# A change to a kernel

A Trainium2 kernel in raw Bass. Each change is traced through the code before it is run; then its result is given, and at the end why.

## The inputs

From the reference program:

~~~python
D_MODEL = 1024
BATCH = 1
SEQ = 512
DEPTH = 1
SSM_HEADS = 16
SSM_HEAD_DIM = 64
SSM_WIDTH = SSM_HEADS * SSM_HEAD_DIM
SSM_GROUPS = 2
SSM_STATE = 128
CONV_WIDTH = 4
CHUNK = 128
CONV_DIM = SSM_WIDTH + 2 * SSM_GROUPS * SSM_STATE
ATT_HEADS = 16
ATT_HEAD_DIM = 64
ATT_WIDTH = ATT_HEADS * ATT_HEAD_DIM
Q_BLOCK = 128
MIX_WIDTH = SSM_WIDTH + ATT_WIDTH
D_FF = 4 * D_MODEL
SPLITS = [SSM_WIDTH,
          SSM_WIDTH + CONV_DIM,
          SSM_WIDTH + CONV_DIM + SSM_HEADS,
          SSM_WIDTH + CONV_DIM + SSM_HEADS + ATT_WIDTH,
          SSM_WIDTH + CONV_DIM + SSM_HEADS + 2 * ATT_WIDTH,
          SSM_WIDTH + CONV_DIM + SSM_HEADS + 3 * ATT_WIDTH]
IN_COLS = SPLITS[-1] + ATT_HEADS
DEEPNORM_ALPHA = (2.0 * DEPTH) ** 0.25
DEEPNORM_BETA = (8.0 * DEPTH) ** -0.25
LN_EPS = 1e-5
RMS_EPS = 1e-5
CHUNK_2 = 64
N_PREV_CHUNKS = 8
BAND = N_PREV_CHUNKS + 1
D_MIX = D_MODEL
HEAD_DIM = 64
ATTN_WIDTH = D_MIX // 2
N_ATTN_HEADS = ATTN_WIDTH // HEAD_DIM
CONV_K = 3
def setup_inputs(seed=0):
    out = dict(first_inputs(seed))
    for name, value in second_inputs(seed + 1).items():
        if name != "x":
            out[name + "_2"] = value
    return out
def setup_inputs(seed=0):
    import zlib
    import numpy as np
    out = dict(_drawn_inputs(seed))
    spreads = {}
    factors = {'b_ada': 2.808,
     'conv_b': 8.0,
     'ssm_norm_w': 2.728,
     'ln1_b': 4.015,
     'ln2_b': 4.179,
     'q_norm_g_2': 8.0,
     'k_norm_g_2': 8.0,
     'rel_bias_2': 8.0}
    for name, (base, spread) in spreads.items():
        noise = np.random.default_rng([zlib.crc32(name.encode()), seed]).standard_normal(out[name].shape)
        drawn = base * np.exp(spread * noise) if base else spread * noise
        out[name] = __import__('jax').numpy.asarray(drawn.astype(out[name].dtype))
    for name, factor in factors.items():
        out[name] = (out[name] * factor).astype(out[name].dtype)
    return out
~~~

## The kernel

This version passes the check below. Parts that the changes do not touch are left out, as marked.

~~~python
from contextlib import ExitStack
import numpy as np
import concourse.bass as bass
from concourse import mybir
F32 = mybir.dt.float32
F32R = mybir.dt.float32r
ALU = mybir.AluOpType
ACT = mybir.ActivationFunctionType
AX = mybir.AxisListType.X
P = 128
S = 512
D = 1024
TB = S // P
# ... lines 14 to 23 left out
ALPHA = 2.0 ** 0.25
LN_EPS, RMS_EPS, EPS2 = 1e-5, 1e-5, 1e-6
FF = 4096
QUARTERS = FF // D
# ... lines 28 to 42 left out
U_FF1 = U_WO2 + 4
QK_UNITS = tuple(range(U_QK, U_QK + 2)) + tuple(range(U_QK1, U_QK1 + 6))
FF_OPS = 11
U_QKV2 = U_FF1 + FF_OPS * QUARTERS
U_CP = U_QKV2 + 6
U_WO3 = U_CP + 4
U_FF2 = U_WO3 + 4
UNITS = U_FF2 + FF_OPS * QUARTERS
FF_SKEW = (FF_OPS - 6) * QUARTERS
# ... lines 52 to 69 left out
OP_M1, OP_M2, OP_M6, OP_M5, OP_M7, OP_M3, OP_M4 = range(4, FF_OPS)
X_BANK, Y_BANK, W_BANK = 6, 4, 2
PRODUCTS = ((OP_M1, X_BANK, True, 0), (OP_M2, W_BANK, True, 1), (OP_M6, X_BANK, False, 2), (OP_M5, Y_BANK, True, 3),
            (OP_M7, X_BANK, False, 0), (OP_M3, Y_BANK, False, 1), (OP_M4, X_BANK, False, 2))
A11, A12A, A12B, A_S2, A_S1, A_S3, A_S4, A22 = range(1, 9)
# ... lines 75 to 82 stand in the diff
LN_ITEMS = [(pair, 4 * half + k) for half in range(2) for pair in range(2) for k in range(4)]
XS_BANKS = (4, 5)
XBC_BANK = (1, 2, 3, 0)
XBC_ORDER = (8, 9, 10, 11, 0, 1, 2, 3, 4, 5, 6, 7)
# ... lines 87 to 104 left out
        self.eng, self.sem, self.n, self.extra = eng, sem, 0, 0
# ... lines 106 to 114 left out
def build(nc, x, c, w_ada, b_ada, w_in, conv_w, conv_b, dt_bias, a_log, d_skip, ssm_norm_w, f_bias,
# ... lines 116 to 118 left out
    with ExitStack() as ctx:
        def sb(name, shape, dt=F32):
            return ctx.enter_context(nc.sbuf_tensor(name, shape, dt))
        def sem(name):
            return ctx.enter_context(nc.semaphore(name))
        bank = [ctx.enter_context(nc.psum_tensor(f"bank{b}", [P, 512], F32)) for b in range(8)]
        raw = sb("raw", [P, 2, 2048])
        w_hi = sb("w_hi", [P, 2, 2048], F32R)
        w_lo = sb("w_lo", [P, 2, 2048], F32R)
        with nc.sbuf_tensor("early", [P, 8192], F32) as early:
# ... lines 129 to 134 left out
        with nc.sbuf_tensor("arena", [P, 22528], F32) as arena:
# ... lines 136 to 141 left out
        def view(at, *dims):
            n = int(np.prod(dims))
            v = arena[:, at:at + n]
            if len(dims) == 2:
                v = v.rearrange("p (a b) -> p a b", a=dims[0])
            elif len(dims) == 3:
                v = v.rearrange("p (a b c) -> p a b c", a=dims[0], b=dims[1])
            return v
# ... lines 150 to 161 left out
        yacc = view(10240, TB, D)
# ... lines 163 to 167 left out
        probT = view(20992, 1280)
        xre = view(0, TB, D)
        x1 = view(14336, TB, D)
# ... lines 171 to 177 stand in the diff
        qkT2 = view(10240, 2, 4, S)
        cp = view(18432, 8, S)
        relt = view(2048, 2, H2, P)
# ... lines 181 to 218 left out
        landed = [sem("landed0"), sem("landed1")]
        dt_hi_made, dt_made, x0_lo = sem("dt_hi_made"), sem("dt_made"), sem("x0_lo")
        z_lo = sem("z_lo")
        w_hi_made, w_lo_made, ticks = sem("w_hi_made"), sem("w_lo_made"), sem("ticks")
# ... lines 223 to 256 left out
        ln_var, ln_rs, ln_made, sum_made = sem("ln_var"), sem("ln_rs"), sem("ln_made"), sem("sum_made")
        band_in = [sem("band_in0"), sem("band_in1")]
        qk_sq, qk_rs, qk_made, q2_t, q2_made = sem("qk_sq"), sem("qk_rs"), sem("qk_made"), sem("q2_t"), sem("q2_made")
        rel_raw, ext_made = sem("rel_raw"), sem("ext_made")
        ext_out, rel_in, rel_made, pool_in = sem("ext_out"), sem("rel_in"), sem("rel_made"), sem("pool_in")
        rel_flip, bias_made = sem("rel_flip"), sem("bias_made")
# ... lines 263 to 269 stand in the diff
        w_out_v = w_out[0].rearrange("(k p) n -> p k n", p=P)
        w_in2_v = w_in_2[0].rearrange("(k p) n -> p k n", p=P)
        w_out2_v = w_out_2[0].rearrange("(k p) n -> p k n", p=P)
        ff_v = [(w_ff_in[0].rearrange("(k p) n -> p k n", p=P), w_ff_out[0].rearrange("(k p) n -> p k n", p=P)),
# ... lines 274 to 290 left out
        def landed_at(u):
            return 16 * (plain(u) // 2 + u % 2 + pairs_loaded(u))
        def slot_landed(u0, i, n):
# ... lines 294 to 306 stand in the diff
            return n if g == 0 and n < 4 else n % 2
        def c_block(n):
            return {READ_M1: (0, 0), READ_M2: (0, 0), READ_M6: (0, 1), READ_M5: (1, 1), READ_M7: (1, 1), READ_M3: (0, 1), READ_M4: (1, 0)}[n]
# ... lines 310 to 338 left out
        def _(sp):
            def load(i, per, u0, src, k, split=True):
                if split and not (isinstance(i, int) and i * per + u0 < 3):
                    sp.wait_ge(w_lo_made, at(i, per, u0 - 1))
                sp.dma_start(raw[:, u0 % 2].rearrange("p (k n) -> p k n", k=k), src).then_inc(landed[u0 % 2], 16)
# ... lines 344 to 350 left out
            def late_ada(n):
                if n < 2:
                    sp.wait_ge(y_mm, 4)
                else:
                    sp.wait_ge(late_sum, n - 1)
                if n in (LATE_FIRST, LATE_FIRST + 1):
                    sp.wait_ge(y_sq, 4)
                    sp.wait_ge(turned, R_SSM + 8)
# ... lines 359 to 361 left out
            def ssd_row(ch):
                if ch >= 2:
                    sp.wait_ge(y_mm, ch - 1)
                else:
                    sp.wait_ge(acs_out, 16)
                sp.dma_start(bc[:, ch % 2], bass.AP(acs_d.tensor, ch * P, [[0, P], [S, 16], [1, P]]))\
                    .then_inc(bc_in[ch % 2], 16)
            def qk_pair(u, p):
                if u >= 3:
                    sp.wait_ge(w_lo_made, u - 1)
                for side, col in enumerate((C_Q, C_K)):
                    sp.dma_start(raw[:, u % 2].rearrange("p (k s n) -> p k s n", k=8, s=2)[:, :, side],
                                 w_in_v[:, :, col + P * p:col + P * p + P]).then_inc(landed[u % 2], 16)
            def prelude():
                sp.wait_ge(cleared, 1)
                sp.dma_start(c_rows[0:KT, :], c.rearrange("a (k p) -> (a k) p", k=KT)).then_inc(c_in, 16)
                for half in range(2):
                    sp.dma_start(ada[:, 0, 4 * half:4 * half + 4], w_ada_v[:, 4 * half:4 * half + 4, 0:512]).then_inc(ada_half[half], 16)
                for n in range(1, 4):
                    sp.dma_start(ada[:, n], w_ada_v[:, :, n * 512:n * 512 + 512]).then_inc(ada_in[n], 16)
                sp.dma_start(xtok, x_v).then_inc(x_in, 16)
                columns(0, 0, U_XBC, w_in_v, C_XBC + P * XBC_ORDER[0])
                sp.wait_ge(cleared, 3)
                sp.dma_start(dt_raw[:, :, 0:16], w_in_v[:, :, C_DT:C_DT + 16]).then_inc(dt_in, 16)
                sp.dma_start(dt_raw[:, :, 32:48], w_in_v[:, :, C_F:C_F + 16]).then_inc(dt_in, 16)
            def fetch(dst, src, k, signal):
                sp.dma_start(dst.rearrange("p (k n) -> p k n", k=k), src).then_inc(signal, 16)
            def feed_forward(u0, g0, w1, w2, b_free):
                for i in range(QUARTERS):
                    u = u0 + FF_OPS * i
                    def up(n):
                        fetch(raw[:, (u0 + n) % 2], w1[:, :, D * i + 256 * n:D * i + 256 * n + 256], 8, landed[(u0 + n) % 2])
                    def down(dst, k, half, signal):
                        fetch(dst, w2[:, 8 * i + 4 * k:8 * i + 4 * k + 4, 512 * half:512 * half + 512], 4, signal)
                    sp.wait_ge(w_lo_made, u - FF_OPS + OP_M7 + 1 if i else u0 - 1)
                    up(0)
                    sp.wait_ge(w_lo_made, u - FF_OPS + OP_M3 + 1 if i else u0)
                    up(1)
                    if i == 0:
# ... lines 401 to 408 stand in the diff
                    down(b21, 1, 0, b_landed[1])
                    for n in (2, 3):
                        sp.wait_ge(w_lo_made, u + n - 1)
                        up(n)
                    for half in range(2):
                        sp.wait_ge(w_lo_made, u + half + 3)
                        down(raw[:, (u0 + half) % 2], half, 1, landed[(u0 + half) % 2])
# ... lines 416 to 436 left out
            sp.dma_start(rel_row[0:H2], rel_bias_2[0][:, 1:NREL]).then_inc(rel_raw, 16)
# ... lines 438 to 458 left out
            for n in (READ_M2, READ_M7, READ_M3):
                pair, half = c_block(n)
                sp.wait_ge(c_read, reads(2 * QUARTERS - 1, n))
                sp.dma_start(out_v[:, 2 * pair:2 * pair + 2, 512 * half:512 * half + 512], x1[:, 2 * pair:2 * pair + 2, 512 * half:512 * half + 512])\
                    .then_inc(out_sent, 16)
            for t in range(2):
                sp.wait_ge(c_read, reads(2 * QUARTERS - 1, READ_M4, t))
                sp.dma_start(out_v[:, 2 + t, 0:512], x1[:, 2 + t, 0:512]).then_inc(out_sent, 16)
            sp.wait_ge(out_sent, 16 * (TB + 1))
        @block.gpsimd
        def _(pool):
# ... lines 470 to 493 left out
            def inv_root(n, src, dst, scale, eps, signal, o=0):
                link(pool.tensor_scalar(st2[:, o:o + n], src, scale, eps, ALU.mult, ALU.add))
                pool.tensor_tensor(dst, st2[:, o:o + n], nhalf[:, 0:n], ALU.pow).then_inc(signal, 1)
# ... lines 497 to 506 left out
            def both_parts(u0):
                pool.wait_ge(landed[u0 % 2], landed_at(u0))
                pool.wait_ge(ticks, 2 * u0 - 2)
# ... lines 510 to 548 left out
            def constant_halves():
# ... lines 550 to 552 left out
                pool.wait_ge(w_lo_made, U_QK)
# ... lines 554 to 560 left out
            def load_row(n, src):
                pool.dma_start(row[:, n], bass.AP(src.tensor, 0, [[0, P], [1, D]])).then_inc(rows_in, 16)
            def relative():
                pool.wait_ge(rel_raw, 16)
                pool.wait_ge(w_lo_made, U_QK1 + 2)
# ... lines 566 to 588 left out
            for part in range(4):
# ... lines 590 to 593 left out
                ins.then_inc(x0_lo if part < 2 else w_lo_made, 1)
# ... lines 595 to 640 left out
            both_parts(U_FF1 + 1)
            pool.memset(yacc, 0.0).then_inc(acc0, 1)
            def ff_lo(u0, i, n):
                u, src = u0 + FF_OPS * i + n, op_source(u0, n)
                pool.wait_ge(w_hi_made, u + 1)
                for part in range(4):
                    cols = slice(512 * part, 512 * part + 512)
                    if part == 3 and n == 0 and i:
                        pool.wait_ge(w_lo_made, u)
                    ins = pool.tensor_tensor(w_lo[:, u % 2, cols], src[:, cols], w_hi[:, u % 2, cols].bitcast(F32), ALU.subtract)
                    if part == 3:
# ... lines 652 to 663 stand in the diff
            load_row(1, ln2_g)
            load_row(2, ln2_b)
            pool.wait_ge(a_lo_made, T_N2 + 4)
            both_parts(U_QKV2 + 1)
# ... lines 668 to 699 left out
            for u in range(U_WO3 + 1, U_FF2 + 2):
                lo(u)
            rms_root(3, EPS2)
            pool.wait_ge(rs_made, 4)
# ... lines 704 to 710 stand in the diff
            def hi(u0, i=0, per=0, late=0):
                act.wait_ge(landed[u0 % 2], landed_at(u0))
                if not (isinstance(i, int) and i * per + u0 < 3):
                    act.wait_ge(ticks, at(i, 2 * per, 2 * u0 - 2 + late))
                act.activation(w_hi[:, u0 % 2], raw[:, u0 % 2], ACT.Copy).then_inc(w_hi_made, 1)
            def turned_hi(r0, buf, k, b, scale, bias=None):
                act.wait_ge(turned, r0 + k + 1)
                if bias is None:
                    act.activation(a_hi[buf][:, k], bank[b][:], ACT.Copy, scale=scale).then_inc(a_hi_made, 1)
                else:
                    act.activation(a_hi[buf][:, k], bank[b][:], ACT.Identity, scale=scale, bias=bias).then_inc(a_hi_made, 1)
            def normalize(turn, t):
                act.wait_ge(ln_shift, 2 * turn + t + 1)
                for part in (slice(0, 512), slice(512, 1024)):
                    act.activation(x1[:, t, part], x1[:, t, part], ACT.Identity, scale=st[:, 8 + t:9 + t], bias=st2[:, 4 + t:5 + t]).then_inc(xhat_made, 1)
            def turned_affine(r0, t0, buf, scale, bias):
                def rest(k):
# ... lines 728 to 730 left out
                    act.activation(tmp[:, k % 2], a_hi[buf][:, k].bitcast(F32), ACT.Identity, scale=-1.0, bias=bias(k)).then_inc(tile_made, 1)
                for k in range(KT):
                    turned_hi(r0, buf, k, k, scale(k), bias(k))
# ... lines 734 to 736 left out
            def affine_items(r0, t0, scale, bias, js):
                def rest(j):
# ... lines 739 to 741 left out
                    act.activation(rest_item(j), a_hi[0][:, k, tokens(pair)].bitcast(F32), ACT.Identity, scale=-1.0, bias=bias(k)).then_inc(tile_made, 1)
                for j in js:
# ... lines 744 to 747 left out
                    act.activation(a_hi[0][:, k, tokens(pair)], turned_item(pair, k), ACT.Identity, scale=scale(k), bias=bias(k)).then_inc(a_hi_made, 1)
                    rest(j)
            def read_rows(u0, s, dst, scale=None, ts=range(TB)):
                for t in ts:
                    act.wait_ge(ticks, 2 * u0 + 3 + t // 2)
                    act.activation(dst(t), bank[4 * s + t][:], ACT.Copy, scale=scale(t) if scale else 1.0).then_inc(evac[s], 1)
# ... lines 754 to 760 left out
            def probabilities(h, src, dst):
                act.wait_ge(mx_made, h + 1)
                for q in range(TB):
                    n = (q + 1) * P
                    act.activation(dst[:, QO[q]:QO[q] + n], src(q), ACT.Exp, bias=mxs[:, h % 2, q:q + 1],
# ... lines 766 to 771 left out
            def fetch_inverse(h):
# ... lines 773 to 775 left out
                dst = inv_row if h < 16 else inv_row2
                act.dma_start(dst[own(h % 2)], bass.AP(inv_d.tensor, S * (h % 2), [[0, HD], [1, S]])).then_inc(inv_in, 16)
            def att_high(pair):
                if pair == 0:
                    act.wait_ge(ticks, 2 * U_WO1)
                act.wait_ge(o_made, 2 * pair + 2)
                act.activation(a_hi[0][:, pair], att[:, pair], ACT.Copy, scale=v1[:, V_ATT + pair:V_ATT + pair + 1]).then_inc(a_hi_made, 1)
# ... lines 783 to 788 left out
            def copy_probT(h, dst):
                if h:
                    act.wait_ge(o_mm, h)
                for m, (b, n) in enumerate(zip(PT_BANKS[h // 16], (4, 4, 2))):
                    act.wait_ge(pt_t, 3 * h + m + 1)
                    act.activation(dst[:, 512 * m:512 * m + n * P], bank[b][:, 0:n * P], ACT.Copy).then_inc(pt_made, 1)
            def ff_hi(u0, g, n):
                i = g % QUARTERS
                u = u0 + FF_OPS * i + n
                if n < 4:
# ... lines 799 to 806 stand in the diff
                act.activation(op_slot(a_hi, slot)[:, ks], src, ACT.Copy).then_inc(op_hi, 1)
            def feed_forward(u0, g):
# ... lines 809 to 817 stand in the diff
                    act.activation(rl[:, j % 2], bank[tile_bank(g, j)][:], ACT.Relu).then_inc(relu_read, 1)
                    act.wait_ge(relu_read, 8 * g + j + 1)
                    if j == 0:
                        act.wait_ge(op_lo, SPLITS_Q * g)
                    act.activation(sq[:, j], rl[:, j % 2], ACT.Square).then_inc(sq_made, 1)
                    if j == 3:
                        act.wait_ge(sq_made, 8 * g + 4)
                        split_high(sq[:, 0:4, 0:256], 0)
# ... lines 826 to 843 stand in the diff
                if g % QUARTERS < QUARTERS - 1:
                    ff_hi(u0, g + 1, 0)
            def small_vectors():
# ... lines 847 to 859 left out
                for dst, src in ((col64[0:16, 0:1], dt_bias), (col64[32:48, 0:1], f_bias), (col64[0:16, 2:3], a_log)):
                    act.dma_start(dst, src.rearrange("a h -> h a")).then_inc(small_in, 16)
                act.dma_start(dsk[:, :], bass.AP(d_skip.tensor, 0, [[0, P], [1, SSM_H]])).then_inc(small_in, 16)
            def g_row(turn, b, place):
                for half in range(2):
                    act.wait_ge(g_mm, 2 * turn + half + 1)
                    act.activation(row[:, place, 512 * half:512 * half + 512], bank[b + half][:], ACT.Copy).then_inc(g_made, 1)
# ... lines 867 to 870 left out
            act.activation(dt_hi, dt_raw, ACT.Copy).then_inc(dt_hi_made, 1)
# ... lines 872 to 878 left out
            act.activation(dtf[0:64, 2], dtf[0:64, 1], ACT.Exp, scale=-1.0).then_inc(dtf_exp, 1)
            def copy_xs(m):
                b = XS_ORDER[m]
                act.wait_ge(xs_t, m + 1)
                dst = xs[:, b // 2, 512 * (b % 2):512 * (b % 2) + 512] if b < 8 else \
                    btok[:, 2 * (b - 8):2 * (b - 8) + 2].rearrange("p a b c -> p (a b c)")
                act.activation(dst, bank[XS_BANKS[m % 2]][:], ACT.Copy).then_inc(xs_made, 1)
# ... lines 886 to 889 left out
            def read_z(d):
                for n in (2 * d, 2 * d + 1):
                    act.wait_ge(ticks, 2 * U_Z + 2 * d + 2)
# ... lines 893 to 906 left out
            for n in range(CT):
                q = XBC_ORDER[n]
                act.wait_ge(ticks, 2 * U_XBC + n + 1)
# ... lines 910 to 939 left out
            def split_hi(n, b):
                pair = n // 2
                act.wait_ge(ticks, 2 * unit_of(n) + n % 2 + 1)
# ... lines 943 to 972 left out
            def wo1_tile(n):
# ... lines 974 to 978 left out
                act.activation(yacc[:, t, 512 * half:512 * half + 512], bank[WO1_BANK[n]][:], ACT.Copy,
                               scale=st[:, 4 + t:5 + t]).then_inc(yacc_read, 1)
# ... lines 981 to 1077 left out
            def mix_hi(j):
                act.wait_ge(tile_made, M_MIX + j + 1)
                act.activation(a_hi[1][:, MIX_K[j]], tmp[:, 0], ACT.Copy).then_inc(a_hi_made, 1)
            def band_high(pair):
                act.wait_ge(o_made, 16 + 2 * pair + 2)
                act.activation(a_hi[1][:, pair], att2[:, pair % 2], ACT.Copy).then_inc(band_hi, 1)
# ... lines 1084 to 1115 left out
        def _(dve):
            link = Link(dve, dve_link)
            def split_affine(m0, buf, scale):
                for k in range(KT):
                    dve.wait_ge(tile_made, m0 + k + 1)
                    dve.scalar_tensor_tensor(a_lo[buf][:, k], bank[k][:], scale(k), tmp[:, k % 2], ALU.mult, ALU.add).then_inc(a_lo_made, 1)
            def split_item(j, m0, scale):
                pair, k = LN_ITEMS[j]
                dve.wait_ge(tile_made, m0 + j + 1)
                dve.scalar_tensor_tensor(a_lo[0][:, k, tokens(pair)], turned_item(pair, k), scale(k), rest_item(j), ALU.mult, ALU.add).then_inc(a_lo_made, 1)
# ... lines 1126 to 1157 left out
            def half_stats(t, half, last=1):
                ins = dve.bn_stats(stat[:, 2 * t + half], x1[:, t, 512 * half:512 * half + 512])
                if half == last:
                    link(ins)
                    link(dve.bn_aggr(mv[:, t], stat[:, 2 * t:2 * t + 2].rearrange("p a b -> p (a b)")))
                    dve.tensor_scalar(mv[:, t, 1:2], mv[:, t, 1:2], LN_EPS, None, ALU.add).then_inc(ln_var, 1)
            def shift(turn, t):
                dve.wait_ge(ln_rs, 4 * turn + t + 1)
                dve.scalar_tensor_tensor(st2[:, 4 + t:5 + t], mv[:, t, 0:1], -1.0, st[:, 8 + t:9 + t], ALU.mult, ALU.mult).then_inc(ln_shift, 1)
            def normalize_half(turn, t, half):
                dve.wait_ge(ln_rs, 4 * turn + t + 1)
                part = x1[:, t, 512 * half:512 * half + 512]
                dve.tensor_scalar(part, part, mv[:, t, 0:1], st[:, 8 + t:9 + t], ALU.subtract, ALU.mult).then_inc(xhat_last, 1)
            def last_tokens(turn, m0, scale):
                split_item(1, m0, scale)
                if turn == 0:
                    half_stats(TB - 1, 1)
                split_item(2, m0, scale)
                normalize_half(turn, 2, 0)
                normalize_half(turn, 3, 0)
                split_item(3, m0, scale)
                normalize_half(turn, 2, 1)
# ... lines 1180 to 1189 stand in the diff
                if t % 2 == 0:
                    dve.wait_ge(even_done, at(i, 2 * p_per, 2 * p0 + t // 2 + 1))
                else:
                    dve.wait_ge(ticks, at(i, 2 * u_per, 2 * u0 + 3 + t // 2))
# ... lines 1194 to 1196 left out
            def act_sums(g, ks, signalled):
                up, down = slice(0, 256), slice(256, 512)
                lower = slice(4 + ks.start, 4 + ks.stop)
                for n, dst, a, b in ((S_S1, s1_sum[:, ks], sq[:, ks, down], sq[:, lower, down]), (S_S3, sq[:, ks, down], sq[:, ks, up], sq[:, ks, down]),
                                     (S_S2, sq[:, ks, up], s1_sum[:, ks], sq[:, ks, up])):
                    ins = dve.tensor_tensor(dst, a, b, ALU.subtract)
# ... lines 1203 to 1207 left out
            def read_product(u, g, n, op, add, before=None):
                pair, half = c_block(n)
                for t in range(2):
                    dve.wait_ge(ticks, 2 * (u + op) + 1 + t)
                    if before is not None:
                        dve.wait_ge(c_read, reads(g, before, t))
                    add(2 * pair + t, slice(512 * half, 512 * half + 512), bank[PRODUCTS[op - OP_M1][1] + t], n in (READ_M6, READ_M7))
            def product_lo(u0, g, op):
                u, src = u0 + FF_OPS * (g % QUARTERS) + op, op_source(u0, op)
# ... lines 1217 to 1275 stand in the diff
                link(dve.tensor_scalar(acc, src(0), cact[:, 0:1], None, ALU.mult))
                for k in range(1, KT):
                    if k == KT // 2 and middle:
                        dve.wait_ge(*middle)
                    if k == KT // 2 and between is not None:
# ... lines 1281 to 1289 left out
            def start():
# ... lines 1291 to 1301 left out
                dve.wait_ge(landed[U_XBC % 2], 16)
                for half in range(2):
                    cols = slice(1024 * half, 1024 * half + 1024)
                    dve.tensor_copy(w_hi[:, U_XBC % 2, cols], raw[:, U_XBC % 2, cols]).then_inc(w_hi_made, 1)
# ... lines 1306 to 1314 left out
            def softplus(part):
                W = [dtf[0:64, n] for n in range(6)]
                if part == 0:
# ... lines 1318 to 1321 left out
                    dve.wait_ge(ticks, 2)
# ... lines 1323 to 1459 left out
            def window_sums(n):
                src, at_ = cp[:, 6 + n], 0
                for lag in (1, 2) if n == 0 else (1, 2, 4, 8):
                    dst = cp[:, at_]
# ... lines 1464 to 1539 left out
            for t in range(TB):
                ins = dve.tensor_tensor(yacc[:, t], yacc[:, t], row[:, 0], ALU.mult)
            link(ins)
            dve.wait_ge(xre_in, 16)
            for t in range(TB):
                link(dve.scalar_tensor_tensor(yacc[:, t], xre[:, t], ALPHA, yacc[:, t], ALU.mult, ALU.add))
            dve.wait_ge(rs_made, 2)
            dve.wait_ge(g_made, 2)
            for half in range(2):
                for t in range(TB):
                    part = slice(512 * half, 512 * half + 512)
                    wait_row(U_WO2 + 2 * half, P_WO2 + half, t)
                    dve.scalar_tensor_tensor(x1[:, t, part], bank[4 * half + t][:], st[:, 4 + t:5 + t], row[:, 0, part],
                                             ALU.mult, ALU.mult).then_inc(evac[half], 1)
                    if half and t == 2:
                        shift(0, 1)
# ... lines 1556 to 1558 left out
                    dve.tensor_tensor(x1[:, t, part], x1[:, t, part], yacc[:, t, part], ALU.add).then_inc(sum_made, 1)
                    if half and t == 1:
                        shift(0, 0)
                    dve.wait_ge(sum_made, 4 * half + t + 1)
                    if not half or t < TB - 1:
                        half_stats(t, half)
            last_tokens(0, M_X1, lambda k: mod[:, 48 + k:49 + k])
# ... lines 1566 to 1601 stand in the diff
            pool_counts()
            head_norm()
            def read_cp(n):
                dve.wait_ge(rrow_made, 1)
                dve.wait_ge(ticks, 2 * U_CP + n + 1)
# ... lines 1607 to 1668 left out
            def add_scaled(t, part, product, negative):
                o = (8 if negative else 12) + t
                dve.scalar_tensor_tensor(x1[:, t, part], product[:], st[:, o:o + 1], x1[:, t, part], ALU.mult, ALU.add).then_inc(c_read, 1)
# ... lines 1672 to 1675 left out
        def _(pe):
# ... lines 1677 to 1680 left out
            def column_tile(u0, n, act_buf, dst, t0=None, i=0, per=0):
                s = u0 % 2
                if n == 0:
                    pe.wait_ge(w_lo_made, at(i, per, u0 + 1))
# ... lines 1685 to 1690 left out
                last.then_inc(ticks, 1)
# ... lines 1692 to 1694 left out
            def two_tiles(u0, s, act_buf, t0, i, per):
                pe.wait_ge(w_lo_made, at(i, per, u0 + 1))
                for m in range(KT + 1):
                    if m < KT:
                        pe.wait_ge(a_lo_made, t0 + m + 1)
                    for n in range(2):
                        if 0 <= m - n < KT:
                            last = column_step(u0, n, act_buf, bank[4 * s + n][:], m - n)
                            if m - n == KT - 1:
                                last.then_inc(ticks, 1)
# ... lines 1705 to 1710 left out
            def row_half(u0, b, s, act_buf, kk0, first, final, wait=None, i=0, per=0, ready=None):
                slot = (u0 + b) % 2
                pe.wait_ge(w_lo_made, at(i, per, u0 + b + 1))
                order = [(k, t) for k in range(4) for t in range(TB)] if b == 0 else [(k, t) for t in range(TB) for k in range(4)]
# ... lines 1715 to 1999 left out
            def v_half(d, b):
# ... lines 2001 to 2008 left out
                last.then_inc(ticks, 1)
# ... lines 2010 to 2090 left out
            def up_tile(u0, g, n):
                i = g % QUARTERS
                u = u0 + FF_OPS * i + n // 2
                if i or n >= 4 or (g and n >= 2):
                    pe.wait_ge(relu_read, 8 * g + n - 1)
                if n % 2 == 0 and not (n == 0 and i):
                    pe.wait_ge(w_lo_made, u + 1)
                for k in range(KT):
                    if n == 0 and i and k % 2 == 0:
                        if k < 6:
                            pe.wait_ge(c0_lo, 3 * (g - 1 - g // QUARTERS) + k // 2 + 1)
                        else:
                            pe.wait_ge(w_lo_made, u + 1)
                    last = column_step(u, n % 2, 0, bank[tile_bank(g, n)][:], k)
                last.then_inc(ticks, 1)
            def product(u0, g, op, b, start, slot):
                u = u0 + FF_OPS * (g % QUARTERS) + op
                i = g % QUARTERS
# ... lines 2109 to 2114 stand in the diff
                        pe.wait_ge(relu_read, 4)
                elif op in free:
                    pe.wait_ge(c_read, reads(g, free[op]))
                pe.wait_ge(op_lo, SPLITS_Q * g + SPLIT_OF[op])
                high, low = op_slot(a_hi, slot), op_slot(a_lo, slot)
                for k in range(4):
                    if op != OP_M1 and k == 0:
                        pe.wait_ge(prod_lo, HALVES_Q * g + op - OP_M1)
                    elif k in (0, 2):
                        pe.wait_ge(w_lo_made, u + 1)
                    if op == OP_M2 and k == 3:
                        pe.wait_ge(op_lo, SPLITS_Q * g + A12B)
                    for t in range(2):
                        a, w = slice(P * t, P * t + P), slice(512 * k, 512 * k + 512)
                        last = three(bank[b + t][:], high[:, k, a], low[:, k, a], w_hi[:, u % 2, w], w_lo[:, u % 2, w], start and k == 0, k == 3, not start)
                        if k == 3:
                            last.then_inc(ticks, 1)
            def feed_forward(u0, g, first):
                for n in range(first, KT):
                    up_tile(u0, g, n)
                for op, b, start, slot in PRODUCTS:
                    product(u0, g, op, b, start, slot)
            first_columns()
            for i in range(QUARTERS):
                feed_forward(U_FF1, i, 0 if i else 4)
# ... lines 2140 to 2149 left out
            def cp_part(n, k0, k1):
                if k0 == 0:
                    if n % 2 == 0:
                        pe.wait_ge(w_lo_made, U_CP + n // 2 + 1)
# ... lines 2154 to 2159 left out
                if k1 == KT:
                    last.then_inc(ticks, 1)
            def mix_rows(t):
# ... lines 2163 to 2166 left out
                if t in (2, 1):
                    last.then_inc(ticks, 1)
# ... lines 2169 to 2192 left out
            for s in range(10):
# ... lines 2194 to 2199 left out
                if s == 8:
                    pe.wait_ge(w_lo_made, U_WO3 + 1)
# ... lines 2202 to 2267 left out
~~~

## The check

Each version is built for the chip and then run in the instruction-level simulator with its race detector on. The run must end, and the outputs must be finite and agree with the reference within bounds. A version can fail by a data race, a semaphore race, a deadlock, NaN or inf, wrong values, a read of memory that it has not written, or a refusal by the build. The simulator fills memory that was never written with NaN and refuses most reads of bytes that still belong to an earlier tile.

## Change 1, to the kernel above

~~~diff
--- before.py
+++ after.py
@@ -75,8 +75,6 @@
 SPLIT_OF = {OP_M1: A11, OP_M2: A12A, OP_M6: A_S2, OP_M5: A_S1, OP_M7: A_S3, OP_M3: A_S4, OP_M4: A22}
 SPLITS_Q = 8
 S_S1, S_S3, S_S2, S_S4 = range(1, 5)
-T_1, T_3, T_2, T_4 = range(1, 5)
-SUM_OF = {OP_M6: T_2, OP_M5: T_1, OP_M7: T_3, OP_M3: T_3, OP_M4: T_4}
 READ_M1, READ_M6, READ_M5, READ_M7, READ_M3, READ_M4, READ_M2 = range(7)
 READS_Q = 12
 HALVES_Q = 6
@@ -171,7 +169,7 @@
         row = view(18432, 4, D)
         rl = view(0, 2, S)
         sq = view(4096, KT, S)
-        b11, b21, t1_sum = view(8192, 2048), view(1024, 2048), view(19456, 2048)
+        b11, b21, t2_sum = view(8192, 2048), view(1024, 2048), view(19456, 2048)
         s1_sum = tmp[:].rearrange("p a (b n) -> p (a b) n", n=256)
         qkv2 = view(4096, 3, TB, 512)
         sq2 = view(0, TB, 512)
@@ -263,7 +261,8 @@
         m_made, m_mm, out_sent = sem("m_made"), sem("m_mm"), sem("out_sent")
         relu_read, sq_made, c_read = sem("relu_read"), sem("sq_made"), sem("c_read")
         op_hi, op_lo, s_made = sem("op_hi"), sem("op_lo"), sem("s_made")
-        t_made, prod_lo, c0_lo = sem("t_made"), sem("prod_lo"), sem("c0_lo")
+        prod_lo, c0_lo, x_read, z_made = sem("prod_lo"), sem("c0_lo"), sem("x_read"), sem("z_made")
+        t1_in, t2_in, t3_in, t4_in = sem("t1_in"), sem("t2_in"), sem("t3_in"), sem("t4_in")
         b_landed = [sem("b11_landed"), sem("b21_landed")]
         w_in_v = w_in[0].rearrange("(k p) n -> p k n", p=P)
         w_ada_v = w_ada[0].rearrange("(k p) n -> p k n", p=P)
@@ -294,13 +293,17 @@
             return landed_at(u0 + n % 2) + 16 * (3 * i + n // 2)
         def op_source(u0, n):
             even, odd = raw[:, u0 % 2], raw[:, (u0 + 1) % 2]
-            return (even, odd, even, odd, b11, b21, b11, t1_sum, even, odd, b21)[n]
+            return (even, odd, even, odd, b11, b21, t2_sum, b11, even, odd, b21)[n]
         def reads(g, n, t=1):
-            last = g % QUARTERS == QUARTERS - 1
-            order = (READ_M1, READ_M2, READ_M6, READ_M5, READ_M7, READ_M3, READ_M4) if last else (READ_M1, READ_M6, READ_M5, READ_M7, READ_M3, READ_M4)
+            if g == QUARTERS - 1:
+                order = (READ_M2, READ_M7, READ_M3, READ_M4)
+            elif g == 2 * QUARTERS - 1:
+                order = (READ_M1, READ_M2, READ_M6, READ_M5, READ_M7, READ_M3, READ_M4)
+            else:
+                order = (READ_M1, READ_M6, READ_M5, READ_M7, READ_M3, READ_M4)
             return reads_before(g) + 2 * order.index(n) + t + 1
         def reads_before(g):
-            return READS_Q * g + 2 * (g // QUARTERS)
+            return READS_Q * g - 4 * (g // QUARTERS)
         def op_slot(buf, slot):
             return buf[1][:, 2 * slot:2 * slot + 2].rearrange("p a (b n) -> p (a b) n", n=256)
         def tile_bank(g, n):
@@ -401,8 +404,7 @@
                         for wait in b_free:
                             sp.wait_ge(*wait)
                     else:
-                        sp.wait_ge(t_made, 4 * (g0 + i - 1) + T_4)
-                        sp.wait_ge(w_lo_made, u - FF_OPS + OP_M6 + 1)
+                        sp.wait_ge(w_lo_made, u - FF_OPS + OP_M5 + 1)
                     down(b11, 0, 0, b_landed[0])
                     if i:
                         sp.wait_ge(w_lo_made, u - FF_OPS + OP_M4 + 1)
@@ -652,12 +654,46 @@
                         ins.then_inc(w_lo_made, 1)
                     elif n == 0 and i:
                         ins.then_inc(c0_lo, 1)
-            def feed_forward(u0):
+            def unit(v):
+                return v.rearrange("p (k n) -> p k n", k=4)
+            def feed_forward(u0, g0, w2):
+                even = raw[:, u0 % 2]
+                def down(i, k, half):
+                    return w2[:, 8 * i + 4 * k:8 * i + 4 * k + 4, 512 * half:512 * half + 512]
+                def t2_start(i):
+                    pool.dma_start(unit(t2_sum), down(i, 0, 0)).then_inc(t2_in, 16)
+                def t2_add(i, half):
+                    pool.wait_ge(t2_in, 48 * (g0 + i) + 16 + 16 * half)
+                    pool.dma_start(unit(t2_sum), down(i, half, 1), accum_op=ALU.add).then_inc(t2_in, 16)
                 for i in range(QUARTERS):
+                    g, u = g0 + i, u0 + FF_OPS * i
                     for n in range(2 if i == 0 else 0, OP_M2):
+                        if i == 0 and n == OP_M1:
+                            t2_add(i, 1)
                         ff_lo(u0, i, n)
+                        if n == 3:
+                            if i == 0:
+                                if g0 == 0:
+                                    pool.wait_ge(ln_made, 4)
+                                t2_start(i)
+                            pool.wait_ge(landed[u0 % 2], slot_landed(u0, i, 4))
+                            pool.dma_start(unit(even), down(i, 1, 1), accum_op=ALU.add).then_inc(t3_in, 16)
+                            if i == 0:
+                                t2_add(i, 0)
+                        elif n == 0:
+                            t2_add(i, 1)
+                    pool.wait_ge(w_lo_made, u + OP_M1 + 1)
+                    pool.dma_start(unit(b11), down(i, 0, 1), accum_op=ALU.add).then_inc(t1_in, 16)
+                    pool.wait_ge(w_lo_made, u + OP_M2 + 1)
+                    pool.wait_ge(t2_in, 48 * g + 48)
+                    pool.dma_start(b21, t2_sum, accum_op=ALU.add).then_inc(t4_in, 16)
+                    if i < QUARTERS - 1:
+                        pool.wait_ge(t4_in, 16 * g + 16)
+                        pool.wait_ge(w_lo_made, u + OP_M6 + 1)
+                        t2_start(i + 1)
+                        t2_add(i + 1, 0)
                 pool.wait_ge(w_lo_made, u0 + FF_OPS * QUARTERS)
-            feed_forward(U_FF1)
+            feed_forward(U_FF1, 0, ff_v[0][1])
             lo(U_QKV2, turn=1, root_at=1)
             for t in range(2, TB):
                 ln_root(1, t)
@@ -704,7 +740,7 @@
             pool.tensor_tensor(st[:, 12:16], st[:, 4:8], st[:, 4:8], ALU.mult).then_inc(r2_made, 1)
             pool.wait_ge(r2_made, 1)
             pool.tensor_scalar(st[:, 8:12], st[:, 12:16], -1.0, None, ALU.mult).then_inc(r2_made, 1)
-            feed_forward(U_FF2)
+            feed_forward(U_FF2, QUARTERS, ff_v[1][1])
         @block.scalar
         def _(act):
             link = Link(act, act_link)
@@ -799,8 +835,12 @@
                     act.wait_ge(landed[(u0 + n) % 2], slot_landed(u0, i, n))
                 elif n in (OP_M1, OP_M2):
                     act.wait_ge(b_landed[n - OP_M1], 16 * g + 16)
+                elif n == OP_M3:
+                    act.wait_ge(landed[(u0 + 1) % 2], slot_landed(u0, i, 5))
+                elif n == OP_M6:
+                    act.wait_ge(t2_in, 48 * g + 48)
                 else:
-                    act.wait_ge(t_made, 4 * g + SUM_OF[n])
+                    act.wait_ge({OP_M5: t1_in, OP_M7: t3_in, OP_M4: t4_in}[n], 16 * g + 16)
                 act.wait_ge(ticks, 2 * u - 2)
                 act.activation(w_hi[:, u % 2], op_source(u0, n), ACT.Copy).then_inc(w_hi_made, 1)
             def split_high(src, slot, ks=slice(0, 4)):
@@ -809,9 +849,10 @@
                 u = u0 + FF_OPS * (g % QUARTERS)
                 if g % QUARTERS:
                     ff_hi(u0, g, 1)
+                early = {0: 2, 2: 3, 6: OP_M1} if g == 0 else {2: 2, 4: 3, 6: OP_M1}
                 for j in range(KT):
-                    if j in (2, 4, 6):
-                        ff_hi(u0, g, {2: 2, 4: 3, 6: OP_M1}[j])
+                    if j in early:
+                        ff_hi(u0, g, early[j])
                     act.wait_ge(ticks, 2 * u + j + 1)
                     if j >= 2:
                         act.wait_ge(sq_made, 8 * g + j - 1)
@@ -826,18 +867,32 @@
                     elif j == 6:
                         act.wait_ge(sq_made, 8 * g + 7)
                         split_high(sq[:, 4:7, 0:256], 1, slice(0, 3))
+                def copy_product(n, op, sign):
+                    pair, half = c_block(n)
+                    for t in range(2):
+                        act.wait_ge(ticks, 2 * (u + op) + 1 + t)
+                        act.activation(yacc[:, 2 * pair + t, 512 * half:512 * half + 512], bank[PRODUCTS[op - OP_M1][1] + t][:], ACT.Copy,
+                                       scale=sign).then_inc(x_read, 1)
+                last = g == QUARTERS - 1
                 ff_hi(u0, g, OP_M2)
                 act.wait_ge(sq_made, 8 * g + 8)
                 split_high(sq[:, 7:8, 0:256], 1, slice(3, 4))
                 act.wait_ge(s_made, 4 * g + S_S2)
                 split_high(sq[:, 0:4, 0:256], 2)
                 split_high(s1_sum, 3)
+                if last:
+                    act.wait_ge(z_made, TB)
+                    copy_product(READ_M1, OP_M1, 1.0)
                 ff_hi(u0, g, OP_M6)
                 ff_hi(u0, g, OP_M5)
+                if last:
+                    copy_product(READ_M6, OP_M6, -1.0)
                 split_high(sq[:, 0:4, 256:512], 0)
                 act.wait_ge(s_made, 4 * g + S_S4)
                 split_high(sq[:, 4:8, 0:256], 1)
                 ff_hi(u0, g, OP_M7)
+                if last:
+                    copy_product(READ_M5, OP_M5, 1.0)
                 split_high(sq[:, 4:8, 256:512], 2)
                 ff_hi(u0, g, OP_M3)
                 ff_hi(u0, g, OP_M4)
@@ -1180,10 +1235,10 @@
                 normalize_half(turn, 3, 1)
                 for j in range(4, 16):
                     split_item(j, m0, scale)
-            def gain(turn):
+            def gain(turn, ts=range(TB)):
                 dve.wait_ge(turned, (R_X1, R_N2)[turn] + 16)
                 dve.wait_ge(rows_in, 32 * turn + 32)
-                for t in range(TB):
+                for t in ts:
                     link(dve.tensor_tensor(x1[:, t], x1[:, t], row[:, 1], ALU.mult))
                     dve.tensor_tensor(x1[:, t], x1[:, t], row[:, 2], ALU.add).then_inc(ln_made, 1)
             def wait_row(u0, p0, t, i=0, u_per=0, p_per=0):
@@ -1217,59 +1272,65 @@
                 dve.wait_ge(w_hi_made, u + 1)
                 for half in range(2):
                     cols = slice(1024 * half, 1024 * half + 1024)
+                    if op == OP_M2 and half:
+                        dve.wait_ge(w_lo_made, u)
                     dve.tensor_tensor(w_lo[:, u % 2, cols], src[:, cols], w_hi[:, u % 2, cols].bitcast(F32), ALU.subtract)                        .then_inc(w_lo_made if half else prod_lo, 1)
             def feed_forward(u0, g, add, last=None):
                 i = g % QUARTERS
                 u = u0 + FF_OPS * i
                 even, odd = raw[:, u0 % 2], raw[:, (u0 + 1) % 2]
+                final = last is not None
                 split_low(g, A11, sq[:, 0:4, 0:256], 0)
-                dve.wait_ge(b_landed[0], 16 * g + 16)
-                dve.wait_ge(landed[u0 % 2], slot_landed(u0, i, 4))
                 if g == 0:
-                    dve.wait_ge(ln_made, 4)
-                dve.tensor_tensor(t1_sum, b11, even, ALU.add).then_inc(t_made, 1)
-                dve.wait_ge(t_made, 4 * g + T_1)
-                dve.wait_ge(landed[(u0 + 1) % 2], slot_landed(u0, i, 5))
-                dve.tensor_tensor(even, even, odd, ALU.add).then_inc(t_made, 1)
+                    gain(0, (2, 3))
                 dve.wait_ge(sq_made, 8 * g + 7)
                 dve.wait_ge(op_lo, SPLITS_Q * g + A11)
                 act_sums(g, slice(0, 3), False)
                 split_low(g, A12A, sq[:, 4:7, 0:256], 1, slice(0, 3))
-                dve.wait_ge(w_lo_made, u + OP_M1 + 1)
-                dve.wait_ge(t_made, 4 * g + T_3)
-                dve.tensor_tensor(b11, b11, even, ALU.add).then_inc(t_made, 1)
                 dve.wait_ge(sq_made, 8 * g + 8)
                 act_sums(g, slice(3, 4), True)
                 split_low(g, A12B, sq[:, 7:8, 0:256], 1, slice(3, 4))
                 product_lo(u0, g, OP_M2)
-                read_product(u, g, READ_M1, OP_M1, add)
+                if not final:
+                    read_product(u, g, READ_M1, OP_M1, add)
                 split_low(g, A_S2, sq[:, 0:4, 0:256], 2)
                 product_lo(u0, g, OP_M6)
                 dve.wait_ge(op_lo, SPLITS_Q * g + A12B)
                 dve.tensor_tensor(sq[:, 4:8, 0:256], sq[:, 4:8, 0:256], sq[:, 0:4, 0:256], ALU.add).then_inc(s_made, 1)
-                if i == QUARTERS - 1:
+                if i == QUARTERS - 1 and not final:
                     read_product(u, g, READ_M2, OP_M2, add, READ_M1)
                 split_low(g, A_S1, s1_sum, 3)
                 product_lo(u0, g, OP_M5)
-                dve.wait_ge(w_lo_made, u + OP_M2 + 1)
-                dve.wait_ge(t_made, 4 * g + T_2)
-                dve.tensor_tensor(b21, b21, b11, ALU.add).then_inc(t_made, 1)
-                read_product(u, g, READ_M6, OP_M6, add)
+                if final:
+                    last(READ_M2, OP_M2, 0)
+                else:
+                    read_product(u, g, READ_M6, OP_M6, add)
                 split_low(g, A_S3, sq[:, 0:4, 256:512], 0)
                 product_lo(u0, g, OP_M7)
-                read_product(u, g, READ_M5, OP_M5, add)
+                if final:
+                    last(READ_M2, OP_M2, 1)
+                else:
+                    read_product(u, g, READ_M5, OP_M5, add)
                 split_low(g, A_S4, sq[:, 4:8, 0:256], 1)
                 product_lo(u0, g, OP_M3)
-                read_product(u, g, READ_M7, OP_M7, add, READ_M5)
+                if final:
+                    dve.wait_ge(x_read, 6)
+                    read_product(u, g, READ_M7, OP_M7, add)
+                else:
+                    read_product(u, g, READ_M7, OP_M7, add, READ_M5)
                 split_low(g, A22, sq[:, 4:8, 256:512], 2)
                 product_lo(u0, g, OP_M4)
-                if last:
-                    last(READ_M2)
-                    last(READ_M7)
-                read_product(u, g, READ_M3, OP_M3, add, READ_M6)
-                if last:
-                    last(READ_M3)
-                read_product(u, g, READ_M4, OP_M4, last or add)
+                if final:
+                    for t in range(2):
+                        last(READ_M3, OP_M3, t)
+                    last(READ_M7, None, 0)
+                    shift(1, 0)
+                    shift(1, 1)
+                    last(READ_M7, None, 1)
+                    read_product(u, g, READ_M4, OP_M4, lambda *a: last(READ_M4, *a))
+                else:
+                    read_product(u, g, READ_M3, OP_M3, add, READ_M6)
+                    read_product(u, g, READ_M4, OP_M4, add)
             def weigh(acc, src, before, signal, middle=None, between=None):
                 for wait in before:
                     dve.wait_ge(*wait)
@@ -1566,36 +1627,39 @@
             dve.wait_ge(acc0, 1)
             def accumulate(t, part, product, negative):
                 dve.tensor_tensor(yacc[:, t, part], yacc[:, t, part], product[:], ALU.subtract if negative else ALU.add).then_inc(c_read, 1)
-            def gated(t, part, dst):
-                link(dve.tensor_tensor(yacc[:, t, part], yacc[:, t, part], row[:, 3, part], ALU.mult))
-                return dve.scalar_tensor_tensor(dst[:, t, part], x1[:, t, part], ALPHA, yacc[:, t, part], ALU.mult, ALU.add)
-            def finish(n):
+            def residual():
+                for t in range(TB):
+                    link(dve.tensor_tensor(yacc[:, t], yacc[:, t], row[:, 3], ALU.mult))
+                    dve.scalar_tensor_tensor(x1[:, t], x1[:, t], ALPHA, yacc[:, t], ALU.mult, ALU.add).then_inc(z_made, 1)
+            def gate_and_add(t, half, count, made):
+                part = slice(512 * half, 512 * half + 512)
+                if count is not None:
+                    dve.wait_ge(c_read, count)
+                    link(dve.tensor_tensor(yacc[:, t, part], yacc[:, t, part], row[:, 3, part], ALU.mult))
+                dve.tensor_tensor(x1[:, t, part], x1[:, t, part], yacc[:, t, part], ALU.add).then_inc(sum_made, 1)
+                dve.wait_ge(sum_made, made)
+                half_stats(t, half, 1 - t // 2)
+            def finish(n, op, t):
+                g = QUARTERS - 1
                 pair, half = c_block(n)
-                made = {READ_M2: 8, READ_M7: 10, READ_M3: 12}[n]
-                part = slice(512 * half, 512 * half + 512)
-                for t in (2 * pair, 2 * pair + 1):
-                    dve.wait_ge(c_read, reads(QUARTERS - 1, n, t % 2))
-                    gated(t, part, x1).then_inc(sum_made, 1)
-                    dve.wait_ge(sum_made, made + t % 2 + 1)
-                    half_stats(t, half, 1 - pair)
-                if n == READ_M3:
-                    shift(1, 0)
-                    shift(1, 1)
-            def last_product(t, part, product, negative):
-                dve.tensor_tensor(x1[:, t, part], product[:], row[:, 3, part], ALU.mult).then_inc(c_read, 1)
+                made = {READ_M2: 9, READ_M3: 11, READ_M7: 13}[n] + t
+                if op is not None:
+                    dve.wait_ge(x_read, {READ_M2: 0, READ_M3: 2}[n] + t + 1)
+                    dve.wait_ge(ticks, 2 * (U_FF1 + FF_OPS * g + op) + 1 + t)
+                    accumulate(2 * pair + t, slice(512 * half, 512 * half + 512), bank[PRODUCTS[op - OP_M1][1] + t], False)
+                gate_and_add(2 * pair + t, half, reads(g, n, t), made)
+            def last_product(n, t, part, product, negative):
+                dve.tensor_tensor(yacc[:, t, part], product[:], row[:, 3, part], ALU.mult).then_inc(c_read, 1)
                 dve.wait_ge(c_read, reads(QUARTERS - 1, READ_M4, t - 2))
-                dve.tensor_tensor(x1[:, t, part], x1[:, t, part], yacc[:, t, part], ALU.add).then_inc(sum_made, 1)
-                dve.wait_ge(sum_made, 13 + t)
-                half_stats(t, 0, 0)
-            gain(0)
+                gate_and_add(t, 0, None, 13 + t)
+            gain(0, (0, 1))
             for i in range(QUARTERS - 1):
                 feed_forward(U_FF1, i, accumulate)
             dve.wait_ge(g_made, 4)
             dve.wait_ge(ln_made, 4)
             dve.wait_ge(c_read, reads_before(QUARTERS - 1))
-            for t in (2, 3):
-                link(gated(t, slice(0, 512), yacc))
-            feed_forward(U_FF1, QUARTERS - 1, accumulate, lambda *a: finish(*a) if len(a) == 1 else last_product(*a))
+            residual()
+            feed_forward(U_FF1, QUARTERS - 1, accumulate, lambda n, *a: (last_product if n == READ_M4 else finish)(n, *a))
             split_item(0, M_N2, lambda k: mod[:, 64 + k:65 + k])
             last_tokens(1, M_N2, lambda k: mod[:, 64 + k:65 + k])
             gain(1)
@@ -2109,6 +2173,8 @@
                 free = {OP_M6: READ_M1, OP_M7: READ_M6, OP_M3: READ_M5, OP_M4: READ_M7}
                 if op == OP_M1:
                     pe.wait_ge(c_read, reads_before(g))
+                elif g == QUARTERS - 1 and op in (OP_M6, OP_M7, OP_M3):
+                    pe.wait_ge(x_read, {OP_M6: 2, OP_M7: 4, OP_M3: 6}[op])
                 elif op == OP_M2:
                     start = i == 0
                     if g == 0:
~~~

### Trace

1. Hunks in order.
 - The `T_*` constants and `SUM_OF` go. `t1_sum` becomes `t2_sum`, arena 19456..21504.
 - `t_made` goes; `x_read`, `z_made` and `t1_in`..`t4_in` come.
 - `op_source` gives M6 `t2_sum` and M5 `b11`. `reads` and `reads_before` are recounted.
 - sp frees `b11` by M5 instead of M6 and T4.
 - Pool forms the weight sums with accumulating DMAs.
 - ACT waits on the new semaphores, hoists two splits in g=0, and copies M1, M6 and M5 to `yacc` in g=3.
 - DVE loses the sums, splits `gain`, adds a wait in `product_lo`, and has a new ending for g=3.
 - PE waits on `x_read` in g=3.

2. Are the sums the same numbers? The old code made T1=B11+B12, T3=B12+B22, T2=B11+T3 and T4=B21+T2. The new `t2_start` loads `down(i, 0, 0)`=B11, then adds halves 0 and 1 of column half 1, which are B12 and B22. `even` holds B12 and gains `down(i, 1, 1)`=B22. `b11` gains B12. `b21` gains `t2_sum`. The new table (`t2_sum, b11, even, odd, b21`) feeds T2, T1, T3, B22, T4 to M6, M5, M7, M3, M4. They match.

3. Is an accumulating DMA legal here? The Trainium skill's DMA page ties accumulate to the gpsimd queue, and these are issued there, float32 to float32, between DRAM or SBUF and SBUF. It also warns that an accumulate loses any other write landing in between, so every one needs a completed predecessor.
 - T2: `t2_add` waits `48 * (g0 + i) + 16 + 16 * half`. For g=0 that is 16 and then 32, with values 16, 32, 48. For g=1 it is 64 and 80, after `t2_start(1)` raised 48 to 64. Each is full completion of the one before.
 - T3: the wait is `slot_landed(u0, i, 4)`, adding 16*(3i+2), the third load of that slot. sp loads it after `w_lo_made >= u+3`, when `up(2)` has been consumed.
 - T1: `w_lo_made >= u+5` means M1's low part has been read from `b11`; its high part came before.
 - T4: `w_lo_made >= u+6` and `t2_in >= 48g+48`.

4. Who reuses those bytes? `t2_start(i + 1)` waits `t4_in >= 16g+16` and M6's low part, so both readers of `t2_sum` are done. sp reloads `b11` after `OP_M5 + 1`; M5's high copy waited for `t1_in`. `b21` waits for M4 (after `t4_in`), `even` for M7 (after `t3_in`), `odd` for M3, whose high copy now waits on slot load 5. Each line includes the DMA's completion.

5. `t2_sum` overlays `row[1]` (19456..20480) and `row[2]` (20480..21504). At g=0 Pool waits `ln_made >= 4` before `t2_start`. At its end the last `w_lo_made` wait covers M4, hence T4's read, before `load_row(1, ln2_g)`. At g=4 there is no `ln_made` wait, and `cp` (18432..22528) has lived there. `t2_start(0)` follows `ff_lo(u0, 0, 3)`, which needs w_hi of unit 3. ACT makes that at j=4, after ticks of up tile 3, whose matmuls need activations that follow the whole mixing stage. That path orders the old readers.

6. Can moving `gain(0, (2, 3))` lock up g=0? Pool waits for it after splitting unit 3. DVE first needs A11, made by ACT at j=3 from ticks of tiles 0..3. The hoisted `ff_hi` for unit 2 at j=0 waits ticks 2u+2, tiles 0 and 1; unit 3 at j=2 waits 2u+4, tiles 2 and 3. `up_tile` in g=0 puts no relu wait on n<4. The load of unit 2 sits behind `b_free` on sp; those entries are left out. On the printed lines there is no cycle.

7. `w_lo_made` has two incrementing engines. DVE's M2 now waits `w_lo_made, u` before its second half, with the local u = base+5, exactly Pool's M1 count. Pool's next increment is at n=0, after a wait on the full count. The removed waits took no needed order with them. T1..T4 waits cannot be met by a later round, since each next round starts after w_lo of its consumer.

8. Steady-state cycle check. Pool waits for M2's low part, then T4, then M6's low part. ACT's M6 needs `t2_in`, already issued; M5 needs T1, issued before Pool waits; M4 needs T4, which needs only M2. PE's next n=0 tile waits `c0_lo` from Pool, which needs only M6's low part from DVE. Nothing points backwards.

9. Counts of `c_read`. g=0..2 give 12 each, 36. g=3 gives four reads, 8, total 44. `reads_before(4)`=48-4=44. g=4..6 reach 80 = `reads_before(7)`, then 14 with READ_M2. `reads` is asked in g=3 only for M2, M7, M3, M4: PE's M6, M7 and M3 take the `x_read` branch, and DVE's `before=READ_M1` call is behind `not final`. Left-out lines may call it too; that cannot be judged.

10. g=3 by values. `residual` leaves x1 = ALPHA*x1 + yacc*row3 and raises `z_made` to 4. ACT waits for 4, then overwrites `yacc` block (0,0) with M1, (0,1) with minus X after M6, (1,1) with M5. DVE adds W to (0,0), subtracts X after M7 from (1,1), adds Y to (0,1), with `x_read` waits 1,2; 6; 3,4. The signs agree with `n in (READ_M6, READ_M7)`. Block (1,0) is product*row3 added to x1, already holding the earlier quarters. Nothing is counted twice.

11. PSUM in g=3. X banks 6,7: M6 waits `x_read` 2, M7 waits 4, M4 waits `c_read` 40 from READ_M7. Y banks 4,5: M3 waits 6. W is read by DVE alone. ACT reads bank 6 while PE may write bank 7, which are separate banks. No shared bank is unordered.

12. Order in g=3. ACT's M6 copy needs M6 ticks, needing A_S2 and M6's low part; DVE makes both before `last(READ_M2, OP_M2, 0)`, which needs only M1's copy and M2 ticks. ACT's M5 copy needs M5's parts, also made. DVE's M3 low part needs ACT past the M5 copy; DVE's `x_read, 6` comes after. PE's M4 needs DVE's M7 read, whose operands precede it. It drains.

13. DVE hazards. The gate multiply waits for `c_read` of its own accumulate, then `link` before the add. x1 from `residual` is read only after `x_read`, which ACT raised beyond `z_made` 4. `sum_made` runs 9,10 (M2), 11,12 (M3), 13 (M7 t0), 14, then 15,16 (M4), matching `made`. Statistics for tokens 0 and 1 aggregate after M3, before `shift`. Tokens 2 and 3 aggregate on half 0. Operands are legal: one PSUM tensor per DVE op, and ACT reads PSUM into SBUF.

14. Weighing: no fault was met. The riskiest new access is Pool's T2 and T4 chain over the `row` bytes; `pool.wait_ge(ln_made, 4)` and the `w_lo_made`/`t4_in` pair before `t2_start(i + 1)` close it. What remains is unseen: `b_free`, other `reads` callers, and the semaphore total, which grows by five. The forecast is a pass.

Verdict before the run: it passes the check (chance of passing: 82 in 100).

### Result

The version passed the check. It also gave the right result on a Trainium2 chip.

## Why change 1 passed

A near version failed with a semaphore race:

~~~text
SemaphoreRace: DVE (I-4224) increments semaphore 107:w_lo_made from 36 to 37 and is not ordered after Pool (I-677)'s wait for it >= 36, which can be met by Pool (I-675) (incremented it to 36) and also by this update: on hardware the wait may pass after either.
~~~

From that version to this one:

~~~diff
--- before.py
+++ after.py
@@ -1273,4 +1273,6 @@
                 for half in range(2):
                     cols = slice(1024 * half, 1024 * half + 1024)
+                    if op == OP_M2 and half:
+                        dve.wait_ge(w_lo_made, u)
                     dve.tensor_tensor(w_lo[:, u % 2, cols], src[:, cols], w_hi[:, u % 2, cols].bitcast(F32), ALU.subtract)                        .then_inc(w_lo_made if half else prod_lo, 1)
             def feed_forward(u0, g, add, last=None):
~~~

The easiest place to break was `w_lo_made`, which Pool and DVE both raise. In each quarter Pool's M1 split brings it to u+5 and DVE's M2 split to u+6. The old `dve.wait_ge(w_lo_made, u + OP_M1 + 1)`, in front of the `b11` sum, put DVE's M2 increment behind Pool's M1 increment. This change removes that sum with its wait, and adds Pool's own `pool.wait_ge(w_lo_made, u + OP_M1 + 1)` before the T1 accumulate.

The near version differs only in lacking `if op == OP_M2 and half: dve.wait_ge(w_lo_made, u)`. Its message fits: Pool I-675 raises the count to 36, Pool I-677 waits for 36, and DVE I-4224 raises 36 to 37 with nothing ordering it behind them. Likely these are the M1 split, the T1 wait and the M2 split of one quarter whose base u is 31; the message names no operation. In `product_lo` the local u is base+5, so the added wait asks for exactly M1's count. DVE's update can then come only after Pool's has made 36, so Pool's wait has one meaning. The rule behind the message: an increment that a `>=` wait did not count is safe if it is ordered after the wait or after the increments that the wait counted; in the near version DVE's was neither.

T1 to T4 stay safe because each accumulating DMA waits for its predecessor's full completion, as the Trainium skill's DMA page requires.

The trace in hindsight. The forecast was right. Step 7 decided it: it found that DVE's new wait is "exactly Pool's M1 count". Its "The removed waits took no needed order with them" is false: the removed `dve.wait_ge(w_lo_made, u + OP_M1 + 1)` carried the order that the new wait restores. Step 8's "T4, which needs only M2" is false, since `pool.wait_ge(t2_in, 48 * g + 48)` also stands before it. Its `c0_lo` "needs only M6's low part from DVE" is false too: the next n=0 split needs ACT's high copy, whose `ticks, 2 * u - 2` covers products through M3, hence DVE's M3 low part. Neither makes a cycle. Steps 5, 6 and 9 leaned on left-out lines; the pass settles `b_free`, other `reads` callers and the semaphore total.

To carry over. When sums move from one engine to DMAs and their waits go, check for every semaphore raised by two engines whether a removed wait ordered one engine's increment behind the other's, and whether each increment that a new wait on that count does not count is ordered after that wait or after the increments that it counts.
